# A change to a kernel

A Trainium2 kernel in Tile for eight cores. Each change is traced through the code before it is run; then its result is given, and at the end why.

## The inputs

From the reference program:

~~~python
D_MODEL = 1024
BATCH = 1
SEQ = 512
DEPTH = 2
CHUNK = 64
Q_BLOCK = 128
HEAD_DIM = 64
N_HEADS_DIFF = 4
DIFF_V_DIM = 2 * HEAD_DIM
N_HEADS_SB = 8
N_HEADS_FOX = 8
W_DIFF = N_HEADS_DIFF * DIFF_V_DIM
W_SB = N_HEADS_SB * HEAD_DIM
W_FOX = N_HEADS_FOX * HEAD_DIM
D_MIX = W_DIFF + W_SB + W_FOX
ROT_DIM = HEAD_DIM // 4
ROPE_THETA = 500000.0
NORM_EPS = 1e-6
IN_SPLITS = [W_DIFF, W_DIFF, W_DIFF, W_DIFF,
             W_SB, W_SB, W_SB, W_SB,
             W_FOX, W_FOX, W_FOX, W_FOX,
             N_HEADS_FOX]
D_IN = sum(IN_SPLITS)
kernel_name = "hybrid_diff_stickbreak_fox_block"
_drawn_inputs = setup_float32
def setup_float32(seed: int = 0) -> dict:
    key = jax.random.key(0)
    ks = jax.random.split(key, 8)
    x = jax.random.normal(ks[0], (BATCH, SEQ, D_MODEL), jnp.float32)
    w_in = jax.random.normal(ks[1], (DEPTH, D_MODEL, D_IN), jnp.float32) * D_MODEL ** -0.5
    forget_bias = jax.random.uniform(ks[2], (DEPTH, N_HEADS_FOX), jnp.float32, minval=1.0, maxval=4.0)
    diff_lambda = 0.1 * jax.random.normal(ks[3], (DEPTH, 4, HEAD_DIM), jnp.float32)
    diff_subln = 1.0 + 0.02 * jax.random.normal(ks[4], (DEPTH, DIFF_V_DIM), jnp.float32)
    w_out = jax.random.normal(ks[5], (DEPTH, D_MIX, D_MODEL), jnp.float32) * D_MIX ** -0.5
    pre_norm = 1.0 + 0.02 * jax.random.normal(ks[6], (DEPTH, D_MODEL), jnp.float32)
    post_norm = 1.0 + 0.02 * jax.random.normal(ks[7], (DEPTH, D_MODEL), jnp.float32)
    return {"x": x, "w_in": w_in, "forget_bias": forget_bias, "diff_lambda": diff_lambda,
            "diff_subln": diff_subln, "w_out": w_out, "pre_norm": pre_norm, "post_norm": post_norm}
def setup_float32(seed=0):
    import zlib
    import numpy as np
    out = dict(_drawn_inputs(seed))
    spreads = {}
    factors = {'diff_subln': 10.127}
    for name, (base, spread) in spreads.items():
        noise = np.random.default_rng([zlib.crc32(name.encode()), seed]).standard_normal(out[name].shape)
        drawn = base * np.exp(spread * noise) if base else spread * noise
        out[name] = __import__('jax').numpy.asarray(drawn.astype(out[name].dtype))
    for name, factor in factors.items():
        out[name] = (out[name] * factor).astype(out[name].dtype)
    return out
def setup_inputs():
    return {k: jnp.asarray(v).astype(jnp.bfloat16) for k, v in setup_float32(0).items()}
~~~

## The kernel

This version passes the check below.

~~~python
import math
from contextlib import ExitStack
import ml_dtypes
import numpy as np
import concourse.bass as bass
from concourse import mybir
from concourse.replica_groups import get_cc_xor_peer_info
AF = mybir.ActivationFunctionType
OP = mybir.AluOpType
BF = mybir.dt.bfloat16
F32 = mybir.dt.float32
X = mybir.AxisListType.X
G8 = [list(range(8))]
EPS = 1e-6
NEG = -1e30
BIG = 1e18
def input_shard_spec():
    return {}
def _bank(parts):
    off, o = {}, 0
    for name, a in parts:
        off[name] = (o, a.shape[1])
        o += a.shape[1]
    return off, np.concatenate([a for _, a in parts], axis=1).astype(ml_dtypes.bfloat16)
def _consts():
    p = np.arange(128)[:, None]
    f = np.arange(128)[None, :]
    masks = [
        ("cmask", np.where(f > p, NEG, 0.0)),
        ("dmask", np.where((p < 64) & (f[:, 64:] >= 64), NEG, 0.0)),
        ("smask", np.where(p >= f, NEG, 0.0)),
        ("ltri", np.where(p >= f, -1.0, 0.0)),
        ("tri", np.where(p <= f, 1.0, 0.0)),
    ]
    inv = 500000.0 ** (-np.arange(0, 16, 2, dtype=np.float64) / 16)
    ang = np.arange(512)[None, :] * inv[:, None]
    rope = np.zeros((2, 16, 2, 512))
    for b, s in ((0, 0.125), (1, 1.0)):
        for d in (0, 8):
            rope[b, d:d + 8, 0] = np.cos(ang) * s
            rope[b, d:d + 8, 1] = np.sin(ang) * (-s if d == 0 else s)
    return _bank(masks) + (rope.astype(ml_dtypes.bfloat16),)
def kernel(tc, ins, outs):
    nc = tc.nc
    x, w_in, w_out = ins["x"][0], ins["w_in"], ins["w_out"]
    out = outs[0][0]
    COFF, cdata, rdata = _consts()
    cdram = nc.inline_tensor(cdata, name="cbank")
    roped = nc.inline_tensor(rdata.reshape(32, 1024), name="ropebank")
    eyed = nc.inline_tensor(np.eye(128).astype(ml_dtypes.bfloat16), name="eyebank")
    pp = np.arange(128)
    paird = nc.inline_tensor(np.where(pp[:, None] % 64 == pp[None, :] % 64, 1.0 / 1024, 0.0).astype(np.float32),
                             name="pairbank")
    comp = np.zeros((8, 128, 2), np.float32)
    for r in range(8):
        comp[r, :, 0] = 1.0 if r % 2 == 0 else 0.0
        comp[r, :, 1] = 0.0 if r % 2 == 0 else -1.0
    compd = nc.inline_tensor(comp, name="compbank")
    nc.scalar.preload_act_table_set("natural_log_exp_and_others")
    with ExitStack() as es:
        cp = es.enter_context(tc.sbuf_pool(name="const", bufs=1))
        wp = es.enter_context(tc.sbuf_pool(name="w", bufs=1))
        ap_ = es.enter_context(tc.sbuf_pool(name="act", bufs=1))
        wk = es.enter_context(tc.sbuf_pool(name="work", bufs=1))
        sm = es.enter_context(tc.sbuf_pool(name="small", bufs=4))
        pR = es.enter_context(tc.psum_pool(name="pR", bufs=2))
        pS = es.enter_context(tc.psum_pool(name="pS", bufs=3))
        pZ = es.enter_context(tc.psum_pool(name="pZ", bufs=3))
        def rbank():
            return pR.tile([128, 512], F32, name="r")
        def sbank():
            return pS.tile([128, 512], F32, name="s")
        def zbank():
            return pZ.tile([128, 512], F32, name="z")
        gains = [cp.tile([128, 2, 512], BF, name=f"gain{i}") for i in range(2)]
        gpre = [gains[0][:, l, :] for l in range(2)]
        gpost = [gains[1][:, l, :] for l in range(2)]
        def by_half(ap):
            return ap.rearrange("o (h c) -> h o c", h=2).to_broadcast([2, 64, 512])
        cb = cp.tile([128, cdata.shape[1]], BF, name="cb")
        triones = cp.tile([128, 512], BF, name="triones")
        pairf = cp.tile([128, 128], F32, name="pairf")
        ident = cp.tile([128, 128], BF, name="ident")
        pid = nc.sync.partition_id()
        rope = cp.tile([128, 2, 512], BF, name="rope")
        gath = [cp.tile([128, 8, 256], BF, name=f"gath{i}") for i in range(2)]
        warmt = cp.tile([128, 512], BF, name="warmt")
        nc.gpsimd.memset(warmt[:], 0.0)
        nc.gpsimd.memset(rope[:, 1, :], 0.0)
        nc.gpsimd.memset(rope[0:64, 0, :], 0.125)
        nc.gpsimd.memset(rope[64:128, 0, :], 1.0)
        xo = cp.tile([128, 512], BF, name="xo")
        nc.sync.dma_start(out=xo[:], in_=x[bass.ds(pid * 64, 64), :].rearrange("t (h c) -> h t c", h=2))
        nc.scalar.dma_start(out=pairf[:], in_=paird[:, :])
        nc.scalar.dma_start(out=ident[:], in_=eyed[:, :])
        nc.sync.dma_start(out=gpre[0], in_=by_half(ins["pre_norm"][0:1, :]))
        lv = cp.tile([128, 2, 4, 64], BF, name="lv")
        nc.gpsimd.dma_start(
            out=lv[:].rearrange("p a b c -> p (a b c)"),
            in_=ins["diff_lambda"].rearrange("(o a) b c -> o (a b c)", o=1).to_broadcast([128, 512]))
        queue = []
        depths = [4]
        def ld(dst, src):
            depth = depths[0]
            d = nc.sync.dma_start(out=dst, in_=src)
            queue.append(d)
            if len(queue) > depth:
                tc.add_manual_dep(d.ins, queue[-1 - depth].ins.name,
                                  mybir.DependencyInfo(mybir.DependencyClass.Sync, mybir.DependencyReason.DATA),
                                  reason="keep the queue short")
        def C(name, a=0, b=None):
            o, n = COFF[name]
            return cb[:, o + a:o + (n if b is None else b)]
        W = []
        for l in range(2):
            W.append(dict(
                qk=[wp.tile([128, 8, 128], BF, name=f"wqk{l}{i}") for i in range(4)],
                v=wp.tile([128, 8, 257], BF, name=f"wv{l}"),
                ga=wp.tile([128, 8, 512], BF, name=f"wga{l}"),
                o=wp.tile([128, 12, 1024], BF, name=f"wo{l}"),
            ))
        def wr(l):
            return w_in[l].rearrange("(k p) n -> p k n", p=128)
        qbase = [(0, 512), (2048, 2560), (4096, 4608), (3584, 5632)]
        def load_T(l, T):
            for half in range(2):
                ld(W[l]["qk"][T][:, :, 64 * half:64 * half + 64], wr(l)[:, :, bass.ds(pid * 64 + qbase[T][half], 64)])
        def load_ff(l):
            with nc.allow_non_contiguous_dma(reason="one forget column"):
                ld(W[l]["v"][:, :, 256:257], wr(l)[:, :, bass.ds(pid + 6144, 1)])
        def load_v(l):
            v, s = W[l]["v"], wr(l)
            ld(v[:, :, 0:64], s[:, :, bass.ds(pid * 64 + 3072, 64)])
            ld(v[:, :, 128:256], s[:, :, bass.ds((pid // 2) * 128 + 1024, 128)])
            ld(v[:, :, 64:128], s[:, :, bass.ds(pid * 64 + 5120, 64)])
        def load_ga(l):
            for i in range(4):
                ld(W[l]["ga"][:, 2 * i:2 * i + 2, :], wr(l)[:, 2 * i:2 * i + 2, 1536:2048])
        def load_wo(l, held=0):
            for m in range(4):
                for i in range(2):
                    r0 = 512 + 512 * i + 128 * m
                    ld(W[l]["o"][64 * i:64 * i + 64, 4 + 2 * m:6 + 2 * m, :],
                       w_out[l, r0:r0 + 128, :].rearrange("(k p) n -> p k n", p=64))
            for m in range(4 - held):
                load_wo_row(l, m)
        def load_wo_row(l, m):
            ld(W[l]["o"][:, m, :], w_out[l, 128 * m:128 * m + 128, :])
        fb = cp.tile([128, 2], BF, name="fb")
        subl = cp.tile([128, 2], BF, name="subl")
        cmp_ = cp.tile([128, 2], F32, name="cmp")
        load_T(0, 0)
        load_T(0, 1)
        for b in range(2):
            nc.sync.dma_start(out=rope[64 * b:64 * b + 16, :, :],
                              in_=roped[16 * b:16 * b + 16, :].rearrange("p (a c) -> p a c", a=2))
        with nc.allow_non_contiguous_dma(reason="small columns"):
            nc.sync.dma_start(out=cmp_[:], in_=compd[bass.ds(pid, 1), :, :].rearrange("o p c -> (o p) c"))
            nc.sync.dma_start(out=subl[:], in_=ins["diff_subln"].rearrange("l p -> p l"))
            nc.sync.dma_start(out=fb[:], in_=ins["forget_bias"][:, bass.ds(pid, 1)].rearrange("l o -> o l")
                              .to_broadcast([128, 2]))
        n0 = len(queue)
        depths[0] = 5
        load_T(0, 2)
        ld(cb[:], cdram[:, :])
        load_ff(0)
        load_v(0)
        behind_gather = queue[n0:]
        ld(triones[:, 0:128], cdram[:, COFF["tri"][0]:COFF["tri"][0] + 128])
        load_T(0, 3)
        load_ga(0)
        ld(gpre[1], by_half(ins["pre_norm"][1:2, :]))
        for l in range(2):
            ld(gpost[l], by_half(ins["post_norm"][l:l + 1, :]))
        load_wo(0)
        behind_gather = [behind_gather]
        QS, KS = [ap_.tile([64, 512], BF, name=n) for n in ("QS", "KS")]
        QD, KD = [ap_.tile([128, 512], BF, name=n)[64:128, :] for n in ("QD", "KD")]
        QF, KF = [ap_.tile([64, 512], BF, name=n) for n in ("QF", "KF")]
        V = ap_.tile([128, 4, 256], BF, name="V")
        negone = cp.tile([128, 128], BF, name="negone")
        mean = cp.tile([128, 128], BF, name="mean")
        nc.gpsimd.memset(negone[:], -1.0)
        nc.gpsimd.memset(triones[:, 128:512], 1.0)
        nc.gpsimd.memset(mean[:], 1.0 / 128)
        epst = cp.tile([128, 1], F32, name="epst")
        nc.vector.memset(epst[:], EPS)
        tiny = cp.tile([128, 1], F32, name="tiny")
        nc.vector.memset(tiny[:], 2.0 ** -64)
        ln64 = cp.tile([128, 1], F32, name="ln64")
        nc.vector.memset(ln64[:], -64 * math.log(2.0))
        onet = cp.tile([128, 1], F32, name="onet")
        nc.vector.memset(onet[:], 1.0)
        lam = cp.tile([128, 2], F32, name="lam")
        coef = cp.tile([128, 2], F32, name="coef")
        sublf = cp.tile([128, 2], F32, name="sublf")
        lprod = cp.tile([128, 2, 2, 64], F32, name="lprod")
        lsum = cp.tile([128, 4], F32, name="lsum")
        lexp = cp.tile([128, 2, 2], F32, name="lexp")
        def small_setup():
            nc.vector.tensor_mul(lprod[:], lv[:, :, 0::2, :], lv[:, :, 1::2, :])
            nc.vector.tensor_reduce(lsum[:], lprod[:].rearrange("p a b c -> p (a b) c"), X, OP.add)
            nc.scalar.activation(lexp[:].rearrange("p a b -> p (a b)"), lsum[:], AF.Exp)
            nc.vector.tensor_sub(lam[:].unsqueeze(2), lexp[:, :, 0:1], lexp[:, :, 1:2])
            for l in range(2):
                li = 0.8 - 0.6 * math.exp(-0.3 * l)
                nc.vector.tensor_scalar(lam[:, l:l + 1], lam[:, l:l + 1], li, None, OP.add)
                nc.vector.tensor_scalar(coef[:, l:l + 1], lam[:, l:l + 1], cmp_[:, 1:2], cmp_[:, 0:1], OP.mult, OP.add)
                nc.vector.tensor_scalar(sublf[:, l:l + 1], subl[:, l:l + 1], 1.0 - li, None, OP.mult)
        xg = cp.tile([128, 512], F32, name="xg")
        def rsqrt_of(src, bias=None):
            lg = sm.tile([128, 1], F32, name="lg")
            nc.scalar.activation(lg[:], src, AF.Ln, bias=epst[:] if bias is None else bias)
            rs = sm.tile([128, 1], F32, name="rs")
            nc.scalar.activation(rs[:], lg[:], AF.Exp, scale=-0.5)
            return rs
        st = [cp.tile([128, 3, 4], F32, name=f"st{l}") for l in range(2)]
        nc.vector.memset(st[0][:, 1:3, 3:4], 0.0)
        def send_h(l, rs):
            h = wk.tile([128, 512], BF, name="h")
            slots = (2, 2, 4)
            hown = [wk.tile([128, n, 64], BF, name=f"hown{i}") for i, n in enumerate(slots)]
            hT = [ap_.tile([128, n, 512], BF, name=f"hT{l}{i}") for i, n in enumerate(slots)]
            halves = [slice(256 * i, 256 * i + 256) for i in range(2)]
            if l == 1:
                for s in halves:
                    nc.vector.scalar_tensor_tensor(hp[:, s], ygg[:, s], r1[:], xg[:, s], OP.mult, OP.add)
            banks = [rbank(), rbank(), sbank()]
            pts = [b[:].bitcast(BF) for b in banks]
            for i, s in enumerate(halves):
                if l == 0:
                    nc.vector.scalar_tensor_tensor(h[:, s], xo[:, s], rs[:], gpre[l][:, s], OP.mult, OP.mult)
                elif i == 0:
                    nc.scalar.activation(h[:, s], hp[:, s], AF.Copy, scale=rs[:])
                else:
                    nc.vector.tensor_scalar(h[:, s], hp[:, s], rs[:], None, OP.mult)
                for c in range(2):
                    c0 = 256 * i + 128 * c
                    dst = pts[c][:, 0:128] if i == 0 else pts[2][:, 128 * c:128 * c + 128]
                    nc.tensor.transpose(dst, h[:, c0:c0 + 128], ident[:])
            for i in range(2):
                nc.scalar.copy(hown[i][:].rearrange("p h t -> p (h t)"), pts[i][:, 0:128])
            last = nc.vector.tensor_copy(hown[2][:].rearrange("p k t -> p (k t)"), pts[2][:, 0:256])
            for d in behind_gather[l]:
                tc.add_manual_dep(d.ins, last.ins.name,
                                  mybir.DependencyInfo(mybir.DependencyClass.Sync, mybir.DependencyReason.DATA),
                                  reason="keep the gather's way free")
            if l == 0:
                small_setup()
            else:
                nc.vector.scalar_tensor_tensor(xn[:], yg[:], r1[:], xo[:], OP.mult, OP.add)
            wps = sbank() if l == 0 else None
            for _ in range(4 if l == 0 else 0):
                nc.tensor.matmul(wps[:], lhsT=warmt[:, 0:128], rhs=warmt[:], start=True, stop=True)
            with tc.collective(replica_groups=G8, shared_outs=[t[:] for t in hT], sems=3) as cc:
                inc = [cc.remote_dma_broadcast_einops(hT[i][:], hown[i][:], remote_sem=cc.sems[i],
                                                      repeat="R p k t -> S p k (R t)") for i in range(3)]
                for i in range(3):
                    cc.wait_inc(cc.sems[i], inc[i], acquire=[hT[i][:]])
            order = [(0, 0, 0), (4, 0, 1), (1, 1, 0), (5, 1, 1), (2, 2, 0), (6, 2, 1), (3, 2, 2), (7, 2, 3)]
            return order, hT, hown
        by_hand = es.enter_context(ExitStack())
        by_hand.enter_context(tc.manual_schedule(engines={mybir.EngineType.PE, mybir.EngineType.Activation,
                                                          mybir.EngineType.DVE, mybir.EngineType.Pool}))
        wps = rbank()
        for _ in range(4):
            nc.tensor.matmul(wps[:], lhsT=warmt[:, 0:128], rhs=warmt[:], start=True, stop=True)
        junk = wk.tile([128, 512], BF, name="junk")
        nc.scalar.activation(junk[:], xo[:], AF.Square, accum_out=st[0][:, 0, 3:4])
        ps0 = rbank()
        nc.tensor.matmul(ps0[:, 0:1], lhsT=pairf[:], rhs=st[0][:, 0, 3:4], start=True, stop=True)
        for _ in range(3):
            nc.tensor.matmul(wps[:], lhsT=warmt[:, 0:128], rhs=warmt[:], start=True, stop=True)
        rs = rsqrt_of(ps0[:, 0:1])
        xcur = xo
        zloc = [(0, 0), (1, 0), (2, 0), (2, 256)]
        zw = [512, 384, 384]
        sloc = [(2, 256), (2, 0), (1, 0), (0, 0)]
        poff = [0, 128, 384, 768]
        for l in range(2):
            w = W[l]
            order, hT, hown = send_h(l, rs)
            def mm_h(ps_ap, T, oi):
                k, i, s = order[oi]
                return nc.tensor.matmul(ps_ap, lhsT=w["qk"][T][:, k, :], rhs=hT[i][:, s, :], start=(oi == 0),
                                        stop=(oi == 7))
            class Silu:
                def __init__(self, ps, n, tag, scale=None):
                    self.ps, self.scale = ps, scale
                    self.e = wk.tile([128, n], F32, name=f"ge{tag}")
                    self.out = wk.tile([128, n], BF if scale is None else F32, name=f"sg{tag}")
                    self.parts = [slice(0, n)]
                    for s_ in self.parts:
                        nc.scalar.activation(self.e[:, s_], ps[:, s_], AF.Exp, scale=-1.0)
                def sigmoid(self):
                    for s_ in self.parts:
                        nc.scalar.activation(self.e[:, s_], self.e[:, s_], AF.Ln, bias=tiny[:], scale=2.0 ** -64)
                    for s_ in self.parts:
                        nc.scalar.activation(self.e[:, s_], self.e[:, s_], AF.Exp, scale=-1.0, bias=ln64[:])
                def mul(self):
                    for s_ in self.parts:
                        if self.scale is None:
                            nc.vector.tensor_mul(self.out[:, s_], self.e[:, s_], self.ps[:, s_])
                        else:
                            nc.vector.scalar_tensor_tensor(self.out[:, s_], self.e[:, s_], self.scale,
                                                           self.ps[:, s_], OP.mult, OP.mult)
                    return self.out
            def warm(n, rhs):
                ps = sbank()
                for _ in range(n):
                    nc.tensor.matmul(ps[:], lhsT=ident[:], rhs=rhs, start=True, stop=True)
            def gate_mm():
                psg = zbank()
                for hh in range(4):
                    for oi, (k, i, s) in enumerate(order):
                        nc.tensor.matmul(psg[:, 64 * hh:64 * hh + 64], lhsT=w["ga"][:, k, 128 * hh:128 * hh + 128],
                                         rhs=hown[i][:, s, :], start=(oi == 0), stop=(oi == 7))
                return psg[:, 0:256]
            if l == 1:
                sga = Silu(gate_mm(), 256, "a", sublf[:, l:l + 1])
                warm(3, A[0][:])
                sga.sigmoid()
                sga.mul()
            p0, p1 = rbank(), rbank()
            for piece in (range(0, 2), range(2, 4), range(4, 8)):
                for ps, T in ((p0, 0), (p1, 1)):
                    for oi in piece:
                        first_mm = mm_h(ps[:], T, oi)
            if l == 1:
                depths[0] = 3
                n0 = len(queue)
                load_T(1, 3)
                load_wo(1)
                for d in queue[n0:]:
                    tc.add_manual_dep(d.ins, first_mm.ins.name,
                                      mybir.DependencyInfo(mybir.DependencyClass.Sync, mybir.DependencyReason.DATA),
                                      reason="keep the gather's way free")
            R0 = wk.tile([128, 512], BF, name="R0")
            nc.scalar.copy(R0[:], p0[:])
            sh = wk.tile([128, 512], BF, name="ropesh")
            nc.vector.stream_shuffle(sh[:], R0[:], list(range(8, 16)) + list(range(0, 8)) + list(range(16, 32)))
            t1 = wk.tile([128, 512], BF, name="ropet1")
            nc.vector.tensor_mul(t1[:], R0[:], rope[:, 0, :])
            t2 = wk.tile([128, 512], BF, name="ropet2")
            nc.vector.tensor_mul(t2[:], sh[:], rope[:, 1, :])
            nc.vector.tensor_add(QD, t1[0:64, :], t2[0:64, :])
            nc.vector.tensor_add(KD, t1[64:128, :], t2[64:128, :])
            nc.scalar.activation(QS[:], p1[0:64, :], AF.Copy, scale=0.125)
            nc.scalar.copy(KS[:], p1[64:128, :])
            p2 = rbank()
            for oi in range(8):
                mm_h(p2[:], 2, oi)
            nc.scalar.activation(QF[:], p2[0:64, :], AF.Copy, scale=0.125)
            nc.scalar.copy(KF[:], p2[64:128, :])
            nu = sm.tile([128, 4], F32, name="nu")
            def vproj(t):
                ps = rbank()
                for oi, (k, i, s) in enumerate(order):
                    nc.tensor.matmul(ps[:, 0:257], lhsT=hT[i][:, s, 128 * t:128 * t + 128], rhs=w["v"][:, k, :],
                                     start=(oi == 0), stop=(oi == 7))
                return ps
            def v_ff(t, ps):
                nc.vector.tensor_scalar(nu[:, t:t + 1], ps[:, 256:257], fb[:, l:l + 1], -1.0, OP.add, OP.mult)
            def vevac(t, ps):
                if t < 2:
                    nc.scalar.copy(V[:, t, :], ps[:, 0:256])
                else:
                    nc.vector.tensor_copy(V[:, t, :], ps[:, 0:256])
            zb = [zbank() for _ in range(3)]
            def zap(j, q0=None):
                b, o = zloc[j]
                q0 = j * 128 if q0 is None else q0
                return zb[b][:, o + q0 - j * 128:o + 512 - j * 128]
            sp = [wk.tile([128, 512], BF, name=f"sp{b}") for b in range(3)]
            sbe = [wk.tile([128, 512], F32, name=f"sbe{b}") for b in range(3)]
            def spap(j, q0=None):
                b, o = zloc[j]
                q0 = j * 128 if q0 is None else q0
                return sp[b][:, o + q0 - j * 128:o + 512 - j * 128]
            def z_mm(j):
                nc.tensor.matmul(zap(j), lhsT=KS[:, 128 * j:128 * j + 128], rhs=QS[:, 128 * j:512],
                                 start=(j != 3), stop=True, skip_group_check=True)
            def z_mask():
                for j in (2, 3, 1, 0):
                    b, o = zloc[j]
                    nc.tensor.matmul(zb[b][:, o:o + 128], lhsT=ident[:], rhs=C("smask"), start=False, stop=True,
                                     skip_group_check=True)
            def z_exp(b):
                nc.scalar.activation(sbe[b][:, 0:zw[b]], zb[b][:, 0:zw[b]], AF.Exp)
            def z_min(b):
                nc.vector.tensor_scalar(sbe[b][:, 0:zw[b]], sbe[b][:, 0:zw[b]], BIG, None, OP.min)
            def z_ln(b):
                nc.scalar.activation(sbe[b][:, 0:zw[b]], sbe[b][:, 0:zw[b]], AF.Ln, bias=onet[:])
            def z_sp(b):
                nc.vector.tensor_max(sp[b][:, 0:zw[b]], zb[b][:, 0:zw[b]], sbe[b][:, 0:zw[b]])
            class Softmax:
                def __init__(self, Q, K, mask, coefc, tag):
                    self.Q, self.K, self.mask, self.coefc, self.tag = Q, K, mask, coefc, tag
                    self.sb = [sbank() for _ in range(3)]
                    self.P = wk.tile([128, 1280], BF, name=f"P{tag}")
                    self.nm = sm.tile([128, 4], F32, name=f"nm{tag}")
                    self.rsum = sm.tile([128, 4], F32, name=f"rsum{tag}")
                    self.rinv = sm.tile([128, 4], F32, name=f"rinv{tag}")
                    self.PT = [None] * 4
                def S(self, i):
                    b, o = sloc[i]
                    return self.sb[b][:, o:o + 128 * (i + 1)]
                def Pi(self, i):
                    return self.P[:, poff[i]:poff[i] + 128 * (i + 1)]
                def forget(self, i, f_):
                    S = self.S(i)
                    for b in range(i + 1):
                        lt = f_[:, b:b + 1].to_broadcast([128, 128])
                        nc.tensor.matmul(S[:, 128 * b:128 * (i + 1)], lhsT=lt, rhs=triones[:, 0:128 * (i + 1 - b)],
                                         start=False, stop=True, skip_group_check=True)
                def score(self, i):
                    nc.tensor.matmul(self.S(i), lhsT=self.Q[:, 128 * i:128 * i + 128],
                                     rhs=self.K[:, 0:128 * (i + 1)], start=(i != 0), stop=True,
                                     skip_group_check=True)
                def masks(self, ii=(3, 2, 1, 0)):
                    m = 128 if self.mask == "cmask" else 64
                    for i in ii:
                        S, n = self.S(i), 128 * (i + 1)
                        nc.tensor.matmul(S[:, n - m:n], lhsT=ident[:], rhs=C(self.mask), start=False, stop=True,
                                         skip_group_check=True)
                def max(self, i):
                    nc.vector.tensor_reduce(self.nm[:, i:i + 1], self.S(i), X, OP.max, negate=True)
                def exp(self, i):
                    nc.scalar.activation(self.Pi(i), self.S(i), AF.Exp, bias=self.nm[:, i:i + 1],
                                         accum_out=self.rsum[:, i:i + 1])
                def norm(self, i, eng=nc.vector):
                    nc.vector.reciprocal(self.rinv[:, i:i + 1], self.rsum[:, i:i + 1])
                    if self.coefc is None:
                        eng.tensor_scalar(self.Pi(i), self.Pi(i), self.rinv[:, i:i + 1], None, OP.mult)
                    else:
                        eng.tensor_scalar(self.Pi(i), self.Pi(i), self.rinv[:, i:i + 1], self.coefc, OP.mult, OP.mult)
                def transpose(self, js, bank):
                    ptf = bank()
                    pt = ptf[:].bitcast(BF)
                    n = sum(512 - 128 * j for j in js)
                    t = wk.tile([128, n], BF, name=f"PT{self.tag}{js[0]}")
                    o = 0
                    for j in js:
                        self.PT[j] = t[:, o:o + 512 - 128 * j]
                        for i in range(j, 4):
                            nc.tensor.transpose(pt[:, o:o + 128],
                                                self.P[:, poff[i] + 128 * j:poff[i] + 128 * j + 128], ident[:])
                            o += 128
                    return t, pt[:, 0:n]
            D = Softmax(QD, KD, "dmask", coef[:, l:l + 1], "d")
            for j, i in ((2, 1), (3, 0), (1, 2), (0, 3)):
                z_mm(j)
                D.score(i)
            z_mask()
            D.masks()
            for b in (2, 1, 0):
                z_exp(b)
            v0 = vproj(0)
            D.max(3)
            z_min(2)
            z_ln(2)
            z_min(1)
            v_ff(0, v0)
            vevac(0, v0)
            D.exp(3)
            v1 = vproj(1)
            z_ln(1)
            D.max(2)
            z_min(0)
            v_ff(1, v1)
            vevac(1, v1)
            D.exp(2)
            v2 = vproj(2)
            z_sp(2)
            z_ln(0)
            D.norm(3, nc.gpsimd)
            D.max(1)
            D.max(0)
            D.exp(1)
            D.norm(2, nc.gpsimd)
            v_ff(2, v2)
            vevac(2, v2)
            v3 = vproj(3)
            F = Softmax(QF, KF, "cmask", None, "f")
            for i in (3, 2, 1, 0):
                F.score(i)
            fe = sm.tile([128, 4], F32, name="fe")
            fs = sm.tile([128, 4], BF, name="fs")
            v_ff(3, v3)
            nc.scalar.activation(fe[:], nu[:], AF.Exp)
            D.exp(0)
            z_sp(1)
            nc.vector.tensor_scalar(fe[:], fe[:], BIG, None, OP.min)
            nc.scalar.activation(fe[:], fe[:], AF.Ln, bias=onet[:])
            D.norm(1, nc.gpsimd)
            D.norm(0, nc.gpsimd)
            if l == 0:
                nc.gpsimd.tensor_mul(xg[:], xo[:], gpre[1])
            nc.vector.tensor_max(fs[:], fe[:], nu[:])
            nc.scalar.copy(V[:, 3, :], v3[:, 0:256])
            z_sp(0)
            def z_cum(j):
                for jj in range(3, j - 1, -1):
                    lt = C("ltri") if jj == j else negone[:]
                    nc.tensor.matmul(zap(j, 128 * jj), lhsT=lt, rhs=spap(jj), start=False, stop=True,
                                     skip_group_check=True)
            z_cum(3)
            z_cum(2)
            for i in (3, 2, 1, 0):
                F.forget(i, fs)
                F.masks((i,))
            z_cum(1)
            td = [D.transpose((2, 3), rbank)]
            z_cum(0)
            A = [wk.tile([128, 512], BF, name=f"A{b}") for b in range(3)]
            def a_exp(b):
                nc.scalar.activation(A[b][:, 0:zw[b]], zb[b][:, 0:zw[b]], AF.Exp)
            p3 = rbank()
            for oi in range(8):
                mm_h(p3[:], 3, oi)
            td.append(D.transpose((0, 1), sbank))
            a_exp(2)
            F.max(3)
            F.exp(3)
            F.max(2)
            F.exp(2)
            F.max(1)
            F.max(0)
            a_exp(1)
            F.exp(1)
            F.exp(0)
            nc.vector.tensor_copy(td[0][0][:], td[0][1])
            a_exp(0)
            F.norm(3)
            F.norm(2)
            F.norm(1)
            F.norm(0)
            nc.vector.tensor_copy(td[1][0][:], td[1][1])
            sgs = Silu(p3[:], 512, "s")
            sgs.sigmoid()
            tf = [F.transpose((2, 3), zbank), F.transpose((0, 1), zbank)]
            nc.vector.tensor_copy(tf[0][0][:], tf[0][1])
            nc.vector.tensor_copy(tf[1][0][:], tf[1][1])
            po = rbank()
            for j in range(4):
                nc.tensor.matmul(po[:, 128 * j:512], lhsT=V[:, j, 128:256], rhs=D.PT[j], start=(j == 0), stop=True,
                                 skip_group_check=True)
            py = sbank()
            for j in range(4):
                b, o = zloc[j]
                nc.tensor.matmul(py[0:64, 128 * j:512], lhsT=V[:, j, 0:64], rhs=A[b][:, o:o + 512 - 128 * j],
                                 start=(j == 0), stop=(j == 3), skip_group_check=True, tile_position=(0, 0))
                nc.tensor.matmul(py[64:128, 128 * j:512], lhsT=V[:, j, 64:128], rhs=F.PT[j],
                                 start=(j == 0), stop=(j == 3), skip_group_check=True, tile_position=(0, 64))
            if l == 0:
                sga_ps = gate_mm()
            else:
                for g in gath:
                    nc.gpsimd.memset(g[:], 0.0)
            warm(3 if l == 0 else 5, A[0][:])
            od = wk.tile([128, 512], BF, name="od")
            nc.scalar.copy(od[:], po[:])
            sgs.mul()
            yb = wk.tile([128, 512], BF, name="yb")
            ylast = nc.vector.tensor_mul(yb[:], py[:], sgs.out[:])
            if l == 0:
                n0 = len(queue)
                depths[0] = 3
                load_T(1, 0)
                load_T(1, 1)
                load_ga(1)
                tc.add_manual_dep(queue[n0].ins, ylast.ins.name,
                                  mybir.DependencyInfo(mybir.DependencyClass.Sync, mybir.DependencyReason.DATA),
                                  reason="keep the exchange's way free")
                n0 = len(queue)
                load_T(1, 2)
                load_ff(1)
                load_v(1)
                behind_gather.append(queue[n0:])
            orecv = wk.tile([128, 8, 64], BF, name="orecv")
            yrecv = wk.tile([128, 8, 64], BF, name="yrecv")
            with tc.collective(replica_groups=G8, shared_outs=[orecv[:], yrecv[:]], sems=2) as cc:
                pairs = [(orecv, od), (yrecv, yb)]
                incs = [cc.remote_dma_broadcast_einops(dst[:], src[:].rearrange("p (s t) -> p s t", s=8),
                                                       remote_sem=cc.sems[i], rearrange="R p S t -> S p R t")
                        for i, (dst, src) in enumerate(pairs)]
                for i, (dst, _) in enumerate(pairs):
                    cc.wait_inc(cc.sems[i], incs[i], acquire=[dst[:]])
            if l == 0:
                sga = Silu(sga_ps, 256, "a", sublf[:, l:l + 1])
                sga.sigmoid()
            o4 = orecv[:].rearrange("p (h c) t -> p h c t", c=2)
            oc = wk.tile([128, 256], F32, name="oc")
            nc.vector.tensor_add(oc[:].rearrange("p (h t) -> p h t", h=4), o4[:, :, 0, :], o4[:, :, 1, :])
            osq = wk.tile([128, 256], BF, name="osq")
            nc.vector.tensor_mul(osq[:], oc[:], oc[:])
            pm = sbank()
            nc.tensor.matmul(pm[:, 0:256], lhsT=mean[:], rhs=osq[:], start=True, stop=True)
            if l == 0:
                sga.mul()
            lg = wk.tile([128, 256], F32, name="dlg")
            nc.scalar.activation(lg[:], pm[:, 0:256], AF.Ln, bias=epst[:])
            nc.scalar.activation(lg[:], lg[:], AF.Exp, scale=-0.5)
            nc.vector.tensor_mul(oc[:], oc[:], sga.out[:])
            ya = wk.tile([128, 4, 64], BF, name="ya")
            nc.vector.tensor_mul(ya[:].rearrange("p h t -> p (h t)"), oc[:], lg[:])
            pyo = [rbank(), rbank(), sbank()]
            yg = wk.tile([128, 512], F32, name="yg")
            pst = sbank()
            cuts = ((0, 224), (224, 192), (416, 96))
            def out_mm(i, kks):
                c0_, n_ = cuts[i]
                for kk in kks:
                    lt = ya[:, kk, :] if kk < 4 else yrecv[:, kk - 4, :]
                    for hf in range(2):
                        c0 = 512 * hf + c0_
                        nc.tensor.matmul(pyo[i][64 * hf:64 * hf + 64, 0:n_], lhsT=lt,
                                         rhs=w["o"][:, kk, c0:c0 + n_], start=(kk == 4), stop=(kk == 3),
                                         tile_position=(0, 64 * hf))
            ks = list(range(4, 12)) + list(range(4))
            out_mm(0, ks[0:8])
            out_mm(1, ks[0:8])
            out_mm(0, ks[8:12])
            out_mm(1, ks[8:12])
            out_mm(2, ks)
            junk2 = wk.tile([128, 512], BF, name="junk2")
            junk3 = wk.tile([128, 512], BF, name="junk3")
            sl = [slice(c, c + n_) for c, n_ in cuts]
            def post(i):
                y = pyo[i][:, 0:cuts[i][1]]
                if l == 0:
                    nc.vector.tensor_mul(yg[:, sl[i]], y, gpost[l][:, sl[i]])
                nc.scalar.activation(junk[:, sl[i]], y, AF.Square, accum_out=st[l][:, i, 0:1])
                if l == 1:
                    nc.vector.tensor_mul(yg[:, sl[i]], y, gpost[l][:, sl[i]])
            def moment1(i):
                if l == 0:
                    nc.vector.scalar_tensor_tensor(junk3[:, sl[i]], yg[:, sl[i]], 2.0, xo[:, sl[i]], OP.mult,
                                                   OP.mult, accum_out=st[l][:, i, 1:2])
            def moment2(i):
                if l == 0:
                    if i < 2:
                        nc.scalar.activation(junk2[:, sl[i]], yg[:, sl[i]], AF.Square, accum_out=st[l][:, i, 2:3])
                        return
                    nc.vector.scalar_tensor_tensor(junk3[:, sl[i]], yg[:, sl[i]], 1.0, yg[:, sl[i]], OP.mult,
                                                   OP.mult, accum_out=st[l][:, i, 2:3])
            post(0)
            post(1)
            moment1(0)
            moment2(0)
            moment2(1)
            post(2)
            for i in (1, 2):
                moment1(i)
            moment2(2)
            if l == 0:
                hp = wk.tile([128, 512], F32, name="hp")
                ygg = wk.tile([128, 512], F32, name="ygg")
                nc.vector.tensor_mul(ygg[:], yg[:], gpre[1])
            n = 4 if l == 0 else 1
            for i in range(3):
                nc.tensor.matmul(pst[:, 0:n], lhsT=pairf[:], rhs=st[l][:, i, 0:n], start=(i == 0), stop=(i == 2))
            if l == 0:
                warm(6, A[0][:])
            lgy = sm.tile([128, 1], F32, name="lg")
            nc.scalar.activation(lgy[:], pst[:, 0:1], AF.Ln, bias=epst[:])
            if l == 0:
                mq = sm.tile([128, 4], F32, name="mq")
                nc.scalar.copy(mq[:], pst[:, 0:4])
            r1 = sm.tile([128, 1], F32, name="rs")
            nc.scalar.activation(r1[:], lgy[:], AF.Exp, scale=-0.5)
            if l == 0:
                xn = wk.tile([128, 512], F32, name="xn0")
                ms = sm.tile([128, 4], F32, name="ms")
                nc.vector.tensor_scalar(ms[:, 2:3], mq[:, 3:4], -1.0, None, OP.mult)
                nc.vector.tensor_scalar(ms[:, 3:4], mq[:, 3:4], EPS, None, OP.add)
                nc.vector.scalar_tensor_tensor(ms[:, 0:1], mq[:, 2:3], r1[:], mq[:, 1:2], OP.mult, OP.add)
                nc.vector.scalar_tensor_tensor(ms[:, 1:2], ms[:, 0:1], r1[:], ms[:, 2:3], OP.mult, OP.max)
                rs = rsqrt_of(ms[:, 1:2], ms[:, 3:4])
                xcur = xn
        xl = [wk.tile([128, 256], BF, name=f"xl{i}") for i in range(2)]
        for i in range(2):
            s = slice(256 * i, 256 * i + 256)
            nc.vector.scalar_tensor_tensor(xl[i][:], yg[:, s], r1[:], xcur[:, s], OP.mult, OP.add)
        by_hand.close()
        parts = [(i, hf) for i in range(2) for hf in range(2)]
        with tc.collective(replica_groups=G8, shared_outs=[g[:] for g in gath], sems=4) as cc:
            for arm in tc.SwitchCoreId([mybir.EngineType.Pool]):
                rank = arm.logical % 8
                to = [get_cc_xor_peer_info(arm.logical - rank + q, q, node_id_4=arm.node_id_4) for q in range(8)]
                me = to[rank]
                for n, (i, hf) in enumerate(parts):
                    p = slice(64 * hf, 64 * hf + 64)
                    cc.remote_dma(gath[i][p, rank, :], xl[i][p, :], remote_sem=cc.sems[n], pid=me.peer_pid,
                                  routing_id=me.peer_routing_id, dma_engine_mask=me.peer_dma_mask)
                if rank == 0:
                    for n, (i, hf) in enumerate(parts):
                        cc.wait_inc(cc.sems[n], sum(t.peer_dma_mask.bit_count() for t in to),
                                    acquire=[gath[i][64 * hf:64 * hf + 64]])
        for i in range(2):
            for hf in range(2):
                c0 = 512 * hf + 256 * i
                eng = nc.sync if hf == 0 else nc.scalar
                eng.dma_start(out=out[:, c0:c0 + 256].rearrange("(r t) c -> t r c", r=8),
                              in_=gath[i][64 * hf:64 * hf + 64, :, :])
~~~

## The check

Each version is built for the chip and then run in the instruction-level simulator with its race detector on. The run must end, and the outputs must be finite and agree with the reference within bounds. A version can fail by a data race, a semaphore race, a deadlock, NaN or inf, wrong values, a read of memory that it has not written, or a refusal by the build. The simulator fills memory that was never written with NaN and refuses most reads of bytes that still belong to an earlier tile. Tile gives a tile its slot at its first write; tiles of one tag take their slots in the order in which the code first writes them, while other ready work may be reordered; a deadlock over slots is found when the kernel is built. The race detector takes semaphore waits and drains, with what follows from them, as order. Queue order serves between TensorE's matmuls and transposes, except in the row-tile case below; on another engine it does not order a compute instruction's write after an earlier compute instruction's read, whatever the distance. It also counts as data races, when nothing orders them, two engines on one PSUM bank and 32-partition quadrant, reads included; two matmuls from different row tiles of one tiling mode into one bank and quadrant; and two Pool instructions in which different Q7 cores both read or both write the same 16 partitions, the cores being counted from each operand's start partition. A wait on an engine's compute instruction covers its earlier compute instructions. Most reads of SBUF or PSUM bytes last written under another tensor's name are refused, padding included.

## Change 1, to the kernel above

~~~diff
--- before.py
+++ after.py
@@ -26,9 +26,10 @@
     p = np.arange(128)[:, None]
     f = np.arange(128)[None, :]
     masks = [
-        ("cmask", np.where(f > p, NEG, 0.0)),
         ("dmask", np.where((p < 64) & (f[:, 64:] >= 64), NEG, 0.0)),
         ("smask", np.where(p >= f, NEG, 0.0)),
+        ("pad", np.zeros((128, 64))),
+        ("cmask", np.where(f > p, NEG, 0.0)),
         ("ltri", np.where(p >= f, -1.0, 0.0)),
         ("tri", np.where(p <= f, 1.0, 0.0)),
     ]
@@ -94,10 +95,7 @@
         nc.scalar.dma_start(out=pairf[:], in_=paird[:, :])
         nc.scalar.dma_start(out=ident[:], in_=eyed[:, :])
         nc.sync.dma_start(out=gpre[0], in_=by_half(ins["pre_norm"][0:1, :]))
-        lv = cp.tile([128, 2, 4, 64], BF, name="lv")
-        nc.gpsimd.dma_start(
-            out=lv[:].rearrange("p a b c -> p (a b c)"),
-            in_=ins["diff_lambda"].rearrange("(o a) b c -> o (a b c)", o=1).to_broadcast([128, 512]))
+        lv = cp.tile([64, 2, 4], BF, name="lv")
         queue = []
         depths = [4]
         def ld(dst, src):
@@ -154,17 +152,18 @@
         for b in range(2):
             nc.sync.dma_start(out=rope[64 * b:64 * b + 16, :, :],
                               in_=roped[16 * b:16 * b + 16, :].rearrange("p (a c) -> p a c", a=2))
-        with nc.allow_non_contiguous_dma(reason="small columns"):
-            nc.sync.dma_start(out=cmp_[:], in_=compd[bass.ds(pid, 1), :, :].rearrange("o p c -> (o p) c"))
-            nc.sync.dma_start(out=subl[:], in_=ins["diff_subln"].rearrange("l p -> p l"))
-            nc.sync.dma_start(out=fb[:], in_=ins["forget_bias"][:, bass.ds(pid, 1)].rearrange("l o -> o l")
-                              .to_broadcast([128, 2]))
         n0 = len(queue)
         depths[0] = 5
         load_T(0, 2)
-        ld(cb[:], cdram[:, :])
+        ld(cb[:, 0:256], cdram[:, 0:256])
         load_ff(0)
         load_v(0)
+        with nc.allow_non_contiguous_dma(reason="small columns"):
+            ld(fb[:], ins["forget_bias"][:, bass.ds(pid, 1)].rearrange("l o -> o l").to_broadcast([128, 2]))
+            ld(lv[:].rearrange("c l a -> c (l a)"), ins["diff_lambda"].rearrange("l a c -> c (l a)"))
+            ld(cmp_[:], compd[bass.ds(pid, 1), :, :].rearrange("o p c -> (o p) c"))
+            ld(subl[:], ins["diff_subln"].rearrange("l p -> p l"))
+        ld(cb[:, 256:], cdram[:, 256:])
         behind_gather = queue[n0:]
         ld(triones[:, 0:128], cdram[:, COFF["tri"][0]:COFF["tri"][0] + 128])
         load_T(0, 3)
@@ -194,19 +193,22 @@
         lam = cp.tile([128, 2], F32, name="lam")
         coef = cp.tile([128, 2], F32, name="coef")
         sublf = cp.tile([128, 2], F32, name="sublf")
-        lprod = cp.tile([128, 2, 2, 64], F32, name="lprod")
-        lsum = cp.tile([128, 4], F32, name="lsum")
+        lprod = cp.tile([64, 2, 2], F32, name="lprod")
         lexp = cp.tile([128, 2, 2], F32, name="lexp")
-        def small_setup():
-            nc.vector.tensor_mul(lprod[:], lv[:, :, 0::2, :], lv[:, :, 1::2, :])
-            nc.vector.tensor_reduce(lsum[:], lprod[:].rearrange("p a b c -> p (a b) c"), X, OP.add)
-            nc.scalar.activation(lexp[:].rearrange("p a b -> p (a b)"), lsum[:], AF.Exp)
-            nc.vector.tensor_sub(lam[:].unsqueeze(2), lexp[:, :, 0:1], lexp[:, :, 1:2])
+        onef = cp.tile([64, 128], F32, name="onef")
+        nc.gpsimd.memset(onef[:], 1.0)
+        def lambda_sums(ls):
+            nc.vector.tensor_mul(lprod[:], lv[:, :, 0::2], lv[:, :, 1::2])
+            nc.tensor.matmul(ls, lhsT=onef[:], rhs=lprod[:].rearrange("p a b -> p (a b)"), start=False, stop=True,
+                             skip_group_check=True)
+        def lambdas(ls):
+            nc.scalar.activation(lexp[:].rearrange("p a b -> p (a b)"), ls, AF.Exp)
+            nc.gpsimd.tensor_sub(lam[:].unsqueeze(2), lexp[:, :, 0:1], lexp[:, :, 1:2])
             for l in range(2):
                 li = 0.8 - 0.6 * math.exp(-0.3 * l)
-                nc.vector.tensor_scalar(lam[:, l:l + 1], lam[:, l:l + 1], li, None, OP.add)
-                nc.vector.tensor_scalar(coef[:, l:l + 1], lam[:, l:l + 1], cmp_[:, 1:2], cmp_[:, 0:1], OP.mult, OP.add)
-                nc.vector.tensor_scalar(sublf[:, l:l + 1], subl[:, l:l + 1], 1.0 - li, None, OP.mult)
+                nc.gpsimd.tensor_scalar(lam[:, l:l + 1], lam[:, l:l + 1], li, None, OP.add)
+                nc.gpsimd.tensor_scalar(coef[:, l:l + 1], lam[:, l:l + 1], cmp_[:, 1:2], cmp_[:, 0:1], OP.mult, OP.add)
+                nc.gpsimd.tensor_scalar(sublf[:, l:l + 1], subl[:, l:l + 1], 1.0 - li, None, OP.mult)
         xg = cp.tile([128, 512], F32, name="xg")
         def rsqrt_of(src, bias=None):
             lg = sm.tile([128, 1], F32, name="lg")
@@ -215,7 +217,8 @@
             nc.scalar.activation(rs[:], lg[:], AF.Exp, scale=-0.5)
             return rs
         st = [cp.tile([128, 3, 4], F32, name=f"st{l}") for l in range(2)]
-        nc.vector.memset(st[0][:, 1:3, 3:4], 0.0)
+        nc.vector.memset(st[0][:, 2:3, 3:4], 0.0)
+        nc.vector.memset(st[0][:, 1:2, 2:3], 0.0)
         def send_h(l, rs):
             h = wk.tile([128, 512], BF, name="h")
             slots = (2, 2, 4)
@@ -228,12 +231,11 @@
             banks = [rbank(), rbank(), sbank()]
             pts = [b[:].bitcast(BF) for b in banks]
             for i, s in enumerate(halves):
-                if l == 0:
-                    nc.vector.scalar_tensor_tensor(h[:, s], xo[:, s], rs[:], gpre[l][:, s], OP.mult, OP.mult)
-                elif i == 0:
-                    nc.scalar.activation(h[:, s], hp[:, s], AF.Copy, scale=rs[:])
+                hp_ = xgp if l == 0 else hp
+                if i == 0:
+                    nc.scalar.activation(h[:, s], hp_[:, s], AF.Copy, scale=rs[:])
                 else:
-                    nc.vector.tensor_scalar(h[:, s], hp[:, s], rs[:], None, OP.mult)
+                    nc.vector.tensor_scalar(h[:, s], hp_[:, s], rs[:], None, OP.mult)
                 for c in range(2):
                     c0 = 256 * i + 128 * c
                     dst = pts[c][:, 0:128] if i == 0 else pts[2][:, 128 * c:128 * c + 128]
@@ -245,9 +247,7 @@
                 tc.add_manual_dep(d.ins, last.ins.name,
                                   mybir.DependencyInfo(mybir.DependencyClass.Sync, mybir.DependencyReason.DATA),
                                   reason="keep the gather's way free")
-            if l == 0:
-                small_setup()
-            else:
+            if l == 1:
                 nc.vector.scalar_tensor_tensor(xn[:], yg[:], r1[:], xo[:], OP.mult, OP.add)
             wps = sbank() if l == 0 else None
             for _ in range(4 if l == 0 else 0):
@@ -266,9 +266,14 @@
         for _ in range(4):
             nc.tensor.matmul(wps[:], lhsT=warmt[:, 0:128], rhs=warmt[:], start=True, stop=True)
         junk = wk.tile([128, 512], BF, name="junk")
-        nc.scalar.activation(junk[:], xo[:], AF.Square, accum_out=st[0][:, 0, 3:4])
+        xgp = wk.tile([128, 512], F32, name="xgp")
+        nc.scalar.activation(junk[:, 0:288], xo[:, 0:288], AF.Square, accum_out=st[0][:, 0, 3:4])
+        nc.vector.scalar_tensor_tensor(junk[:, 288:512], xo[:, 288:512], 1.0, xo[:, 288:512], OP.mult, OP.mult,
+                                       accum_out=st[0][:, 1, 3:4])
+        nc.vector.tensor_mul(xgp[:], xo[:], gpre[0])
         ps0 = rbank()
-        nc.tensor.matmul(ps0[:, 0:1], lhsT=pairf[:], rhs=st[0][:, 0, 3:4], start=True, stop=True)
+        for i in range(2):
+            nc.tensor.matmul(ps0[:, 0:1], lhsT=pairf[:], rhs=st[0][:, i, 3:4], start=(i == 0), stop=(i == 1))
         for _ in range(3):
             nc.tensor.matmul(wps[:], lhsT=warmt[:, 0:128], rhs=warmt[:], start=True, stop=True)
         rs = rsqrt_of(ps0[:, 0:1])
@@ -462,13 +467,17 @@
             z_min(1)
             v_ff(0, v0)
             vevac(0, v0)
+            if l == 0:
+                ls = zb[1][:, 384:388]
+                lambda_sums(ls)
+                lambdas(ls)
             D.exp(3)
             v1 = vproj(1)
+            vevac(1, v1)
             z_ln(1)
             D.max(2)
             z_min(0)
             v_ff(1, v1)
-            vevac(1, v1)
             D.exp(2)
             v2 = vproj(2)
             z_sp(2)
@@ -482,21 +491,22 @@
             vevac(2, v2)
             v3 = vproj(3)
             F = Softmax(QF, KF, "cmask", None, "f")
-            for i in (3, 2, 1, 0):
+            for i in (3, 2):
                 F.score(i)
             fe = sm.tile([128, 4], F32, name="fe")
+            na = sm.tile([128, 4], F32, name="na")
             fs = sm.tile([128, 4], BF, name="fs")
             v_ff(3, v3)
-            nc.scalar.activation(fe[:], nu[:], AF.Exp)
+            nc.vector.scalar_tensor_tensor(na[:], nu[:], -1.0, nu[:], OP.mult, OP.min)
+            nc.scalar.activation(fe[:], na[:], AF.Exp)
+            nc.scalar.activation(fe[:], fe[:], AF.Ln, bias=onet[:])
             D.exp(0)
             z_sp(1)
-            nc.vector.tensor_scalar(fe[:], fe[:], BIG, None, OP.min)
-            nc.scalar.activation(fe[:], fe[:], AF.Ln, bias=onet[:])
+            nc.vector.scalar_tensor_tensor(fs[:], nu[:], 0.0, fe[:], OP.max, OP.add)
             D.norm(1, nc.gpsimd)
             D.norm(0, nc.gpsimd)
             if l == 0:
                 nc.gpsimd.tensor_mul(xg[:], xo[:], gpre[1])
-            nc.vector.tensor_max(fs[:], fe[:], nu[:])
             nc.scalar.copy(V[:, 3, :], v3[:, 0:256])
             z_sp(0)
             def z_cum(j):
@@ -506,18 +516,23 @@
                                      skip_group_check=True)
             z_cum(3)
             z_cum(2)
-            for i in (3, 2, 1, 0):
+            for i in (3, 2):
+                F.forget(i, fs)
+                F.masks((i,))
+            for i in (1, 0):
+                F.score(i)
+            for i in (1, 0):
                 F.forget(i, fs)
                 F.masks((i,))
             z_cum(1)
             td = [D.transpose((2, 3), rbank)]
-            z_cum(0)
             A = [wk.tile([128, 512], BF, name=f"A{b}") for b in range(3)]
             def a_exp(b):
                 nc.scalar.activation(A[b][:, 0:zw[b]], zb[b][:, 0:zw[b]], AF.Exp)
             p3 = rbank()
             for oi in range(8):
                 mm_h(p3[:], 3, oi)
+            z_cum(0)
             td.append(D.transpose((0, 1), sbank))
             a_exp(2)
             F.max(3)
@@ -530,13 +545,13 @@
             F.exp(1)
             F.exp(0)
             nc.vector.tensor_copy(td[0][0][:], td[0][1])
-            a_exp(0)
             F.norm(3)
             F.norm(2)
             F.norm(1)
             F.norm(0)
             nc.vector.tensor_copy(td[1][0][:], td[1][1])
             sgs = Silu(p3[:], 512, "s")
+            a_exp(0)
             sgs.sigmoid()
             tf = [F.transpose((2, 3), zbank), F.transpose((0, 1), zbank)]
             nc.vector.tensor_copy(tf[0][0][:], tf[0][1])
@@ -560,20 +575,22 @@
             warm(3 if l == 0 else 5, A[0][:])
             od = wk.tile([128, 512], BF, name="od")
             nc.scalar.copy(od[:], po[:])
+            yb = wk.tile([128, 512], BF, name="yb")
+            sgs.parts = [slice(0, 256), slice(256, 512)]
             sgs.mul()
-            yb = wk.tile([128, 512], BF, name="yb")
-            ylast = nc.vector.tensor_mul(yb[:], py[:], sgs.out[:])
+            for s_ in sgs.parts:
+                ylast = nc.vector.tensor_mul(yb[:, s_], py[:, s_], sgs.out[:, s_])
             if l == 0:
                 n0 = len(queue)
-                depths[0] = 3
+                depths[0] = 4
                 load_T(1, 0)
                 load_T(1, 1)
                 load_ga(1)
+                load_T(1, 2)
                 tc.add_manual_dep(queue[n0].ins, ylast.ins.name,
                                   mybir.DependencyInfo(mybir.DependencyClass.Sync, mybir.DependencyReason.DATA),
                                   reason="keep the exchange's way free")
                 n0 = len(queue)
-                load_T(1, 2)
                 load_ff(1)
                 load_v(1)
                 behind_gather.append(queue[n0:])
@@ -639,16 +656,16 @@
                                                    OP.mult, accum_out=st[l][:, i, 1:2])
             def moment2(i):
                 if l == 0:
-                    if i < 2:
-                        nc.scalar.activation(junk2[:, sl[i]], yg[:, sl[i]], AF.Square, accum_out=st[l][:, i, 2:3])
+                    if i == 0:
+                        a = slice(sl[0].start, sl[1].stop)
+                        nc.scalar.activation(junk2[:, a], yg[:, a], AF.Square, accum_out=st[l][:, 0, 2:3])
                         return
-                    nc.vector.scalar_tensor_tensor(junk3[:, sl[i]], yg[:, sl[i]], 1.0, yg[:, sl[i]], OP.mult,
+                    nc.vector.scalar_tensor_tensor(junk2[:, sl[i]], yg[:, sl[i]], 1.0, yg[:, sl[i]], OP.mult,
                                                    OP.mult, accum_out=st[l][:, i, 2:3])
             post(0)
             post(1)
             moment1(0)
             moment2(0)
-            moment2(1)
             post(2)
             for i in (1, 2):
                 moment1(i)
~~~

### Trace

1. The hunks in order.
 - `_consts`: bank order becomes dmask 64, smask 128, pad 64, cmask 128, ltri 128, tri 128 columns.
 - `lv` becomes [64, 2, 4]; its Pool DMA goes.
 - fb, lv, cmp, subl go through `ld` after `load_v(0)`; cb arrives in two pieces, and all join `behind_gather`.
 - `small_setup` splits into `lambda_sums` (DVE, PE) and `lambdas` (ACT, Pool); new `onef`, smaller `lprod`, no `lsum`.
 - The `st[0]` memsets move to cells (2,3) and (1,2).
 - `send_h`: layer 0 scales the new `xgp`.
 - The opening square splits at column 288 over ACT and DVE; two matmuls into `ps0`.
 - Lambdas go into `zb[1][:, 384:388]`; `vevac(1)` moves up.
 - F scores split in two pairs; softplus is rewritten with `na`.
 - `z_cum(0)` moves behind p3, `a_exp(0)` behind the `Silu` constructor.
 - The `yb` product is halved; `load_T(1, 2)` moves, depth 3 becomes 4.
 - `moment2(0)` covers two cuts.

2. Constant bank. Offsets are dmask 0, smask 64, pad 192, cmask 256, ltri 384, tri 512; width 640. The split `cb[:, 0:256]` and `cb[:, 256:]` falls on cmask's start. `D.masks` and `z_mask` use columns 0:192, the first piece; cmask and ltri use the second. `triones` takes `COFF["tri"][0]` = 512 to 640 from DRAM. Every lookup goes by name, so the pad shifts nothing wrongly.

3. Do the held loads form a cycle? The list now has 2+1+1+3+4+1 = 12 DMAs, each depending on `last`, the DVE copy into `hown[2]`. Work in front of `last`: the squares read xo, `xgp` reads xo and gpre[0], the statistics read pairf, the transposes read ident. None of those is among the 12. fb's first reader is `v_ff(0)`, lv's is `lambda_sums`, cmp's and subl's are `lambdas`; all come after `send_h(0)`. The depth edges `queue[-1 - depth]` point only to earlier DMAs. No cycle.

4. The lv view. diff_lambda is [2, 4, 64]; in `"l a c -> c (l a)"` the a step is 64 and the l step 256 = 4·64, so they merge to 8 elements of step 64. The target is 64 partitions by 8 contiguous elements. The strided source is inside `allow_non_contiguous_dma`. `lv[:, :, 0::2]` gives a = 0, 2 and `1::2` gives 1, 3, as before. `lprod` is [64, l, pair] in F32.

5. The lambda matmul. lhsT onef is [64,128] F32 and rhs is [64,4] F32, so each of 128 output rows holds the sum over c: the former reduction over 64 values, replicated. `start=False` raises the question of stale bits at columns 384:388. `zb[1]` holds only j = 1 (`zloc[1] = (1, 0)`, width 384), and `z_mm(1)` has `start=(j != 3)` = True with 128 output rows. By the Trainium skill's PSUM page, such a matmul clears the bits of the whole 2 KiB bank in every quadrant written, untouched columns included. `z_mask` for j = 1 sets only columns 0:128. Hence the four columns have clear bits, and the first write overwrites. If an F32 product takes several passes, later ones add to a bit then set. No seed is needed.

6. Collisions on that bank. `z_exp(1)` (ACT) precedes the lambda matmul in code; the matmul then writes; ACT reads `ls` into lexp; later `z_sp(1)` (DVE) reads columns 0:384 and `z_cum(1)` (PE) writes. Columns differ but the bank and quadrants are one. Tile's dependency tracker works by bank within a tensor, and `ls` is a slice of `zb[1]`, so each pair of engines is serialised. Row tiles: K = 64 from partition 0 is the same row tile as `z_mm` with KS and QS; the row-64 matmuls of `D.score` write other banks. vproj(0) and vproj(1), the PE neighbours, use full K into pR banks.

7. Can the lambda step stall? PE waits for `lprod` (DVE after `v_ff(0)`) and for `z_exp(1)` (ACT, already ahead). ACT then waits on `ls` after `vevac(0)`, whose vproj(0) is ahead on PE. Pool waits on lexp, cmp, subl. Nothing waited for stands behind the waiter. `coef` is written before `D.norm(3, nc.gpsimd)` in code; `sublf` before `sga`. All these Pool operands are SBUF, start at partition 0 and have 128 partitions, so each Q7 core keeps to its own 16. `lam` is rewritten in place on Pool: Tile tracks these dependencies and places their waits.

8. Opening statistics. ACT writes cell (0,3) from columns 0:288, DVE cell (1,3) from 288:512; the outputs in `junk` are disjoint. `ps0` sums both with start on i = 0, stop on i = 1. At the layer's end `pst` reads rows 0 to 2, columns 0:4. Column 3 is (0,3)+(1,3)+0, with (2,3) memset. Column 2 is (0,2) for 0:416, (1,2) memset zero, (2,2) from DVE. Columns 0 and 1 are written for each i by `post` and `moment1`. All twelve cells are defined, and none counted twice. `moment2(0)` reads yg 0:416, after `post(0)` and `post(1)` wrote it.

9. `xgp` is xo·gpre[0] over 512 columns, written before `send_h(0)`. `hp_ = xgp if l == 0 else hp` evaluates only the chosen name, so the unset `hp` is not touched at l = 0. ACT scales half 0, DVE half 1; both halves of h exist before the transposes. Only rounding differs, and xgp is F32. Space: xgp +2048, onef +512, cb +128, na about +128; lv and lprod give back about 2000 bytes. Growth is small.

10. Softplus. `na` = min(−nu, nu) = −|nu|; exp lies in (0, 1]; Ln with bias 1; then max(nu, 0) + that. This is softplus(nu) without overflow, so the dropped clamp is not needed. `nu` has all four columns after `v_ff(3)`; `fs` precedes `F.forget`. `vevac(1)` and `v_ff(1)` read one pR bank on two engines; Tile orders them.

11. Slots of tag s. D's banks end with D.exp(3), D.exp(2), and D.exp(0) for `sb[2]`. F.score(3) and F.score(2) first write two banks; F.score(1), then 0, write `sb[2]` later. Does PE wait on ACT work behind it? `D.exp(0)` follows fe's Exp and Ln, which need `na`, which needs vproj(3), ahead on PE. Flags: score(1) starts the bank, score(0) has start False on disjoint columns, and forget(1), forget(0) come after both. Nothing in `sb[2]` is cleared mid-group.

12. The tail. PE: `z_cum(1)`, td[0], p3, `z_cum(0)`, td[1] on tag s. td[1] needs an F bank, freed by `F.exp(3)`, which on ACT follows only `a_exp(2)`; both have their PE inputs done. ACT then runs the Exp of p3 and `a_exp(0)`; p3 and `z_cum(0)` are ahead of td[1]. tf[0], tf[1] take the z banks freed by `a_exp(2)` and `a_exp(1)`, and `gate_mm` the one freed by `a_exp(0)`, which waits on no transpose of F. The r order td[0], p3, po is unchanged. `A[0]` is written before py reads it.

13. Gate halves. `sgs.parts` changes only after `sigmoid`, so `mul` writes 0:256 and 256:512 of out from a complete e; yb's halves together cover 512. `ylast` is the second. `load_T(1, 2)` fills `wqk12`, a tile of its own, before layer 1 reads it. load_ff(1) and load_v(1) stay held behind the layer-1 gather copy, and no reader comes ahead of it.

14. Weighing. No certain fault was found and no possible one remains with a named cause. The riskiest new access is the `start=False` write to `zb[1][:, 384:388]`; `start=(j != 3)` in `z_mm(1)` closes its bits, and bank tracking on the shared tensor closes its collisions. The forecast is that the version passes, with some doubt left for the lambda chain on Pool.

Verdict before the run: it passes the check (chance of passing: 88 in 100).

### Result

The version passed the check.

## Why change 1 passed

A near version deadlocked:

~~~text
concourse.bass_interp.DeadlockException: Deadlock detected!
Tile s_378 (needed by I-379, InstMatmult from kernel.py::203) is waiting for a slot of tag 's' (without tag= or offset=, a tile's tag is its name) of pool 'pS' (bufs=3); all of that tag's slots are held by s_336, s_337, s_338.
If the tiles on a line above must be live at the same time, raise bufs= for their tag or give some of them another tag.
Core 0, ins I-380, InstActivation from kernel.py::207 deadlocked waiting for instruction I-379, InstMatmult from kernel.py::203 to complete in instruction I-380
[cut]
~~~

From that version to this one:

~~~diff
--- before.py
+++ after.py
@@ -198,12 +198,10 @@
         onef = cp.tile([64, 128], F32, name="onef")
         nc.gpsimd.memset(onef[:], 1.0)
-        def lambda_sums():
+        def lambda_sums(ls):
             nc.vector.tensor_mul(lprod[:], lv[:, :, 0::2], lv[:, :, 1::2])
-            ls = sbank()
-            nc.tensor.matmul(ls[:, 0:4], lhsT=onef[:], rhs=lprod[:].rearrange("p a b -> p (a b)"), start=True,
-                             stop=True)
-            return ls
+            nc.tensor.matmul(ls, lhsT=onef[:], rhs=lprod[:].rearrange("p a b -> p (a b)"), start=False, stop=True,
+                             skip_group_check=True)
         def lambdas(ls):
-            nc.scalar.activation(lexp[:].rearrange("p a b -> p (a b)"), ls[:, 0:4], AF.Exp)
+            nc.scalar.activation(lexp[:].rearrange("p a b -> p (a b)"), ls, AF.Exp)
             nc.gpsimd.tensor_sub(lam[:].unsqueeze(2), lexp[:, :, 0:1], lexp[:, :, 1:2])
             for l in range(2):
@@ -471,5 +469,6 @@
             vevac(0, v0)
             if l == 0:
-                ls = lambda_sums()
+                ls = zb[1][:, 384:388]
+                lambda_sums(ls)
                 lambdas(ls)
             D.exp(3)
@@ -499,5 +498,5 @@
             fs = sm.tile([128, 4], BF, name="fs")
             v_ff(3, v3)
-            nc.vector.tensor_scalar(na[:], nu[:], 0.0, -1.0, OP.abs_max, OP.mult)
+            nc.vector.scalar_tensor_tensor(na[:], nu[:], -1.0, nu[:], OP.mult, OP.min)
             nc.scalar.activation(fe[:], na[:], AF.Exp)
             nc.scalar.activation(fe[:], fe[:], AF.Ln, bias=onet[:])
~~~

The place where this could most easily have broken is the scratch for the lambda sums. At that point `D` holds all three slots of tag `s`: `self.sb = [sbank() for _ in range(3)]` under `bufs=3`. `D.exp(3)`, `D.exp(2)`, `D.exp(1)` and `D.exp(0)` stand later in code.

The near version took a fourth bank there, `ls = sbank()`. Its message names the result: s_378, needed by matmul I-379, waits for a slot while s_336, s_337 and s_338 hold all of them, and activation I-380 waits for I-379. Counted from the hunk header `-198`, kernel.py::203 is the lambda matmul and kernel.py::207 the Exp into lexp; that Exp, I-380, stands ahead of `D.exp(3)` on the hand-ordered ACT queue, so the slots can never come free.

This version takes no slot: `ls = zb[1][:, 384:388]` lies in a live z bank past `zw[1]` = 384. The price is `start=False`. By the Trainium skill's PSUM page, a `first_mm` matmul clears the written-bits of the whole bank in the quadrants it writes; `start=(j != 3)` in `z_mm(1)` does so, and `z_mask` sets bits only in columns 0:128. The four columns are therefore overwritten, not added to stale data.

The deciding rule, that a tag has only `bufs` live tiles, comes from the code and the message.

On a chip. No chip run of this version is shown, and a pass in the simulator leaves that open.

The trace in hindsight. The forecast was right. Step 5 shows that the bits of columns 384:388 are clear, and step 7 that nothing waits on work behind it. No step says that the scratch asks for no tag `s` slot, the point on which the near version failed.

Step 12 holds only at l = 0 in one place: "`gate_mm` the one freed by `a_exp(0)`". tf[0] and tf[1] take the banks of `a_exp(2)` and `a_exp(1)`, and `a_exp(0)` does free the third, but only at l = 0 is `gate_mm()` called there; at l = 1 it is called at the loop's start. The order is unharmed. Step 9 is false where it says that both halves of h exist before the transposes: the loop in `send_h` issues the transposes of half 0 before it scales half 1, and each half need only be written before its own two transposes, which it is.

Step 7 says Tile handles the Pool chain's waits; that leans on the scheduler, not on a printed line. The pass settles in the simulator the doubt left for the Pool chain in step 14. The near version's `OP.abs_max` line has no run of its own that blames it.

To carry over. When a change adds a PSUM scratch under a hand-set order, count the live tiles of its tag against `bufs`; if it borrows columns of a live bank with `start=False`, find the matmul that cleared that bank's bits and check nothing set those columns since.
